# Post-mix normalisation: a warm-up square root on the scalar engine and a later place for the vector engine's last early feed-forward weight split

A Trainium2 kernel in raw Bass, reviewed for correctness before it was run.

## The reference

~~~python
import math
import jax, jax.numpy as jnp
from jax import lax
import numpy as np
D_MODEL = 1024
BATCH = 1
SEQ = 512
DEPTH = 1
DEC_BATCH = 8
DEC_SEQ = 4
PAST_LEN = 4096
PAGE_SIZE = 128
H_RET = 4
DK_RET = D_MODEL // H_RET
DV_RET = 2 * DK_RET
D_RET_QK = H_RET * DK_RET
D_RET_V = H_RET * DV_RET
RET_CHUNK = 128
ROPE_BASE = 10000.0
GN_EPS = 1e-5
D_RNN = 1536
RNN_BLOCK = 128
N_RNN_BLOCKS = D_RNN // RNN_BLOCK
CONV_W = 4
LRU_C = 8.0
D_FF = -(-8 * D_MODEL // (3 * 256)) * 256
RMS_EPS = 1e-6
IN_WIDTHS = (D_RET_QK, D_RET_QK, D_RET_V, D_RET_V, D_RNN, D_RNN)
N_IN = sum(IN_WIDTHS)
SPLITS = tuple(int(s) for s in np.cumsum(IN_WIDTHS)[:-1])
kernel_name = "retnet_rglru_parallel_gated_decoder_step"
def rmsnorm(x, w):
    xf = x.astype(jnp.float32)
    y = xf * lax.rsqrt(jnp.mean(xf * xf, axis=-1, keepdims=True) + RMS_EPS)
    return (y * w.astype(jnp.float32)).astype(x.dtype)
def apply_rope(x, pos):
    half = x.shape[-1] // 2
    inv = ROPE_BASE ** (-jnp.arange(half, dtype=jnp.float32) / half)
    ang = pos.astype(jnp.float32)[:, None] * inv[None, :]
    cos = jnp.cos(ang)[None, :, None, :]
    sin = jnp.sin(ang)[None, :, None, :]
    x1, x2 = x[..., :half], x[..., half:]
    return jnp.concatenate([x1 * cos - x2 * sin, x1 * sin + x2 * cos], axis=-1)
def retention_log_gamma():
    return jnp.log(1.0 - 2.0 ** (-5.0 - jnp.arange(H_RET, dtype=jnp.float32)))
def retention_chunk(q, k, v, s, lg):
    C = q.shape[1]
    idx = jnp.arange(C, dtype=jnp.float32)
    diff = idx[:, None] - idx[None, :]
    causal = diff >= 0
    decay = jnp.where(causal[None], jnp.exp(jnp.where(causal, diff, 0.0)[None] * lg[:, None, None]), 0.0)
    scores = jnp.einsum('bihd,bjhd->bhij', q, k) * decay[None]
    intra = jnp.einsum('bhij,bjhe->bihe', scores, v)
    q_dec = jnp.exp((idx + 1.0)[:, None] * lg[None, :])
    cross = jnp.einsum('bihd,bhde->bihe', q, s) * q_dec[None, :, :, None]
    k_dec = jnp.exp((C - 1.0 - idx)[:, None] * lg[None, :])
    s_new = jnp.exp(C * lg)[None, :, None, None] * s + jnp.einsum('bjhd,bjhe->bhde', k * k_dec[None, :, :, None], v)
    return intra + cross, s_new
def retention(q, k, v, s0):
    B, T, H, _ = q.shape
    lg = retention_log_gamma()
    C = RET_CHUNK if T % RET_CHUNK == 0 else T
    n = T // C
    def to_chunks(t):
        return t.reshape(B, n, C, H, t.shape[-1]).swapaxes(0, 1)
    def step(s, qkv):
        qc, kc, vc = qkv
        o, s = retention_chunk(qc, kc, vc, s, lg)
        return s, o
    s_last, o = lax.scan(step, s0, (to_chunks(q), to_chunks(k), to_chunks(v)))
    return o.swapaxes(0, 1).reshape(B, T, H, -1), s_last
def causal_conv(xr, buf, w, b):
    xc = jnp.concatenate([buf, xr], axis=1)
    T = xr.shape[1]
    y = b
    for j in range(CONV_W):
        y = y + xc[:, j:j + T] * w[j]
    return y, xc[:, -(CONV_W - 1):]
def rg_lru(xc, h0, w_a, b_a, w_x, b_x, lru_param):
    B, T, _ = xc.shape
    xb = xc.reshape(B, T, N_RNN_BLOCKS, RNN_BLOCK)
    r = jax.nn.sigmoid(jnp.einsum('btnd,nde->btne', xb, w_a.astype(jnp.float32)).reshape(B, T, D_RNN) + b_a.astype(jnp.float32))
    i = jax.nn.sigmoid(jnp.einsum('btnd,nde->btne', xb, w_x.astype(jnp.float32)).reshape(B, T, D_RNN) + b_x.astype(jnp.float32))
    log_a = -LRU_C * r * jax.nn.softplus(-lru_param.astype(jnp.float32))
    a = jnp.exp(log_a)
    beta = jnp.sqrt(-jnp.expm1(2.0 * log_a))
    bterm = beta * (i * xc)
    bterm = bterm.at[:, 0].add(a[:, 0] * h0)
    def combine(left, right):
        al, bl = left
        ar, br = right
        return al * ar, ar * bl + br
    _, h = lax.associative_scan(combine, (a, bterm), axis=1)
    return h, h[:, -1]
def hybrid_layer(x, c, pos, s_ret, h_rnn, conv_buf, p):
    dt = x.dtype
    f32 = jnp.float32
    B, T, _ = x.shape
    mod = (jax.nn.silu(c) @ p['w_ada'] + p['b_ada'])[:, None, :]
    sh1, sc1, g1, sh2, sc2, g2 = jnp.split(mod, 6, axis=-1)
    h = rmsnorm(x, p['norm_pre_mix']) * (1 + sc1) + sh1
    q, k, v, g, xr, gr = jnp.split(h @ p['w_in'], SPLITS, axis=-1)
    q = apply_rope(q.astype(f32).reshape(B, T, H_RET, DK_RET), pos)
    k = apply_rope(k.astype(f32).reshape(B, T, H_RET, DK_RET), pos) * (DK_RET ** -0.5)
    v = v.astype(f32).reshape(B, T, H_RET, DV_RET)
    o, s_new = retention(q, k, v, s_ret.astype(f32))
    mu = jnp.mean(o, axis=-1, keepdims=True)
    var = jnp.mean(jnp.square(o - mu), axis=-1, keepdims=True)
    o = (o - mu) * lax.rsqrt(var + GN_EPS)
    ret_y = (o.reshape(B, T, D_RET_V) * p['ret_gn_w'].astype(f32) * jax.nn.silu(g.astype(f32))).astype(dt)
    branch_ret = ret_y @ p['w_br_ret']
    xconv, conv_new = causal_conv(xr, conv_buf.astype(dt), p['conv_w'], p['conv_b'])
    hseq, h_last = rg_lru(xconv.astype(f32), h_rnn.astype(f32), p['w_rg_a'], p['b_rg_a'], p['w_rg_x'], p['b_rg_x'], p['lru_param'])
    rnn_y = (hseq * jax.nn.gelu(gr.astype(f32))).astype(dt)
    branch_rnn = rnn_y @ p['w_br_rnn']
    gates = jax.nn.sigmoid((h @ p['w_mgate'] + p['b_mgate']).astype(f32)).astype(dt)
    ga, gb = jnp.split(gates, 2, axis=-1)
    mixed = (ga * branch_ret + gb * branch_rnn) @ p['w_out']
    x = x + g1 * rmsnorm(mixed, p['norm_post_mix'])
    h2 = rmsnorm(x, p['norm_pre_ffn']) * (1 + sc2) + sh2
    fg, fu = jnp.split(h2 @ p['w_ffn_in'], 2, axis=-1)
    ff = (jax.nn.silu(fg) * fu) @ p['w_ffn_out']
    x = x + g2 * rmsnorm(ff, p['norm_post_ffn'])
    return x, s_new, h_last, conv_new
def setup_inputs(seed: int = 0) -> dict:
    key = jax.random.key(seed)
    ks = jax.random.split(key, 32)
    f32 = jnp.float32
    def nrm(k, shape, scale):
        return jax.random.normal(k, shape, f32) * scale
    u = jax.random.uniform(ks[20], (DEPTH, D_RNN), f32, 0.9, 0.999)
    s = u ** (1.0 / LRU_C)
    lru_param = jnp.log(s) - jnp.log1p(-s)
    return {
        'x_prompt': nrm(ks[0], (BATCH, SEQ, D_MODEL), 1.0),
        'x_sample': nrm(ks[1], (DEC_BATCH, DEC_SEQ, D_MODEL), 1.0),
        'state_ret': nrm(ks[2], (DEPTH, DEC_BATCH, H_RET, DK_RET, DV_RET), 0.3),
        'state_rnn_h': nrm(ks[3], (DEPTH, DEC_BATCH, D_RNN), 0.5),
        'state_rnn_conv': nrm(ks[4], (DEPTH, DEC_BATCH, CONV_W - 1, D_RNN), 1.0),
        'c_prompt': nrm(ks[5], (BATCH, D_MODEL), 1.0),
        'c_sample': nrm(ks[6], (DEC_BATCH, D_MODEL), 1.0),
        'w_ada': nrm(ks[7], (DEPTH, D_MODEL, 6 * D_MODEL), D_MODEL ** -0.5),
        'b_ada': nrm(ks[8], (DEPTH, 6 * D_MODEL), 0.02),
        'norm_pre_mix': 1.0 + nrm(ks[9], (DEPTH, D_MODEL), 0.02),
        'norm_post_mix': 1.0 + nrm(ks[10], (DEPTH, D_MODEL), 0.02),
        'norm_pre_ffn': 1.0 + nrm(ks[11], (DEPTH, D_MODEL), 0.02),
        'norm_post_ffn': 1.0 + nrm(ks[12], (DEPTH, D_MODEL), 0.02),
        'w_in': nrm(ks[13], (DEPTH, D_MODEL, N_IN), D_MODEL ** -0.5),
        'ret_gn_w': 1.0 + nrm(ks[14], (DEPTH, D_RET_V), 0.02),
        'w_br_ret': nrm(ks[15], (DEPTH, D_RET_V, D_MODEL), D_RET_V ** -0.5),
        'conv_w': nrm(ks[16], (DEPTH, CONV_W, D_RNN), CONV_W ** -0.5),
        'conv_b': nrm(ks[17], (DEPTH, D_RNN), 0.02),
        'w_rg_a': nrm(ks[18], (DEPTH, N_RNN_BLOCKS, RNN_BLOCK, RNN_BLOCK), RNN_BLOCK ** -0.5),
        'b_rg_a': nrm(ks[19], (DEPTH, D_RNN), 0.02),
        'w_rg_x': nrm(ks[21], (DEPTH, N_RNN_BLOCKS, RNN_BLOCK, RNN_BLOCK), RNN_BLOCK ** -0.5),
        'b_rg_x': nrm(ks[22], (DEPTH, D_RNN), 0.02),
        'lru_param': lru_param,
        'w_br_rnn': nrm(ks[23], (DEPTH, D_RNN, D_MODEL), D_RNN ** -0.5),
        'w_mgate': nrm(ks[24], (DEPTH, D_MODEL, 2 * D_MODEL), D_MODEL ** -0.5),
        'b_mgate': nrm(ks[25], (DEPTH, 2 * D_MODEL), 0.02),
        'w_out': nrm(ks[26], (DEPTH, D_MODEL, D_MODEL), D_MODEL ** -0.5),
        'w_ffn_in': nrm(ks[27], (DEPTH, D_MODEL, 2 * D_FF), D_MODEL ** -0.5),
        'w_ffn_out': nrm(ks[28], (DEPTH, D_FF, D_MODEL), D_FF ** -0.5),
    }
def reference(x_prompt, x_sample, state_ret, state_rnn_h, state_rnn_conv, c_prompt, c_sample,
              w_ada, b_ada, norm_pre_mix, norm_post_mix, norm_pre_ffn, norm_post_ffn,
              w_in, ret_gn_w, w_br_ret, conv_w, conv_b, w_rg_a, b_rg_a, w_rg_x, b_rg_x,
              lru_param, w_br_rnn, w_mgate, b_mgate, w_out, w_ffn_in, w_ffn_out):
    pos_p = jnp.arange(SEQ, dtype=jnp.int32)
    pos_s = PAST_LEN + jnp.arange(DEC_SEQ, dtype=jnp.int32)
    xp, xs = x_prompt, x_sample
    rp, rs, hp, hs, cp, cs = [], [], [], [], [], []
    for l in range(DEPTH):
        p = dict(w_ada=w_ada[l], b_ada=b_ada[l], norm_pre_mix=norm_pre_mix[l], norm_post_mix=norm_post_mix[l],
                 norm_pre_ffn=norm_pre_ffn[l], norm_post_ffn=norm_post_ffn[l], w_in=w_in[l], ret_gn_w=ret_gn_w[l],
                 w_br_ret=w_br_ret[l], conv_w=conv_w[l], conv_b=conv_b[l], w_rg_a=w_rg_a[l], b_rg_a=b_rg_a[l],
                 w_rg_x=w_rg_x[l], b_rg_x=b_rg_x[l], lru_param=lru_param[l], w_br_rnn=w_br_rnn[l],
                 w_mgate=w_mgate[l], b_mgate=b_mgate[l], w_out=w_out[l], w_ffn_in=w_ffn_in[l], w_ffn_out=w_ffn_out[l])
        s0 = jnp.zeros((BATCH, H_RET, DK_RET, DV_RET), jnp.float32)
        h0 = jnp.zeros((BATCH, D_RNN), jnp.float32)
        b0 = jnp.zeros((BATCH, CONV_W - 1, D_RNN), x_prompt.dtype)
        xp, s_p, h_p, c_p = hybrid_layer(xp, c_prompt, pos_p, s0, h0, b0, p)
        xs, s_s, h_s, c_s = hybrid_layer(xs, c_sample, pos_s, state_ret[l], state_rnn_h[l], state_rnn_conv[l], p)
        rp.append(s_p.astype(state_ret.dtype)); rs.append(s_s.astype(state_ret.dtype))
        hp.append(h_p.astype(state_rnn_h.dtype)); hs.append(h_s.astype(state_rnn_h.dtype))
        cp.append(c_p.astype(state_rnn_conv.dtype)); cs.append(c_s.astype(state_rnn_conv.dtype))
    return (xp, xs, jnp.stack(rp), jnp.stack(rs), jnp.stack(hp), jnp.stack(hs), jnp.stack(cp), jnp.stack(cs))
_drawn_inputs = setup_inputs
def setup_inputs(seed=0):
    import zlib
    import numpy as np
    out = dict(_drawn_inputs(seed))
    spreads = {}
    factors = {'norm_pre_mix': 3.263,
     'norm_post_mix': 5.113,
     'norm_pre_ffn': 13.121,
     'norm_post_ffn': 23.748,
     'ret_gn_w': 6.015,
     'b_rg_a': 21.615,
     'b_rg_x': 7.283,
     'b_mgate': 8.0}
    for name, (base, spread) in spreads.items():
        noise = np.random.default_rng([zlib.crc32(name.encode()), seed]).standard_normal(out[name].shape)
        drawn = base * np.exp(spread * noise) if base else spread * noise
        out[name] = __import__('jax').numpy.asarray(drawn.astype(out[name].dtype))
    for name, factor in factors.items():
        out[name] = (out[name] * factor).astype(out[name].dtype)
    return out
~~~

## The kernel before

This version passed the check below.

Parts that the change does not touch are left out, as marked.

~~~python
from contextlib import ExitStack
import math
import numpy as np
import concourse.bass as bass
from concourse import mybir
ALU = mybir.AluOpType
ACT = mybir.ActivationFunctionType
F32 = mybir.dt.float32
F32R = mybir.dt.float32r
P = 128
D = 1024
KD = D // P
SEQ = 512
NB = 8
TS = 4
NS = NB * TS
T = SEQ + NS
HALF = T // 2
NSEQ = 1 + NB
PAST = 4096
H = 4
DK = 256
DV = 512
DR = 1536
NR = DR // P
FF = 2816
NF = FF // P
JT = SEQ // P
ET = DV // P
GN_EPS = 1e-5
RMS_EPS = 1e-6
GELU_C = 2.0 * math.sqrt(2.0 / math.pi)
VEC = {}
# ... lines 34 to 39 left out
NVEC = _at
FIRST_VEC = VEC["n_post"][0]
GROUPS = 4
CON = {}
# ... lines 44 to 48 left out
NCON = _at
FIRST_CON = CON["kdec"][0]
RAW = 2
STATES = 4
ADA_RING = 13
ADA_EARLY = 3
RING = 3
AHEAD = 2
COLS = 1024
ADA_BLOCKS = 6
FIRST_BLOCKS = 2
ADA_COLS = COLS // GROUPS
ROWS = 32
def gamma(h):
    return float(np.float32(1.0) - np.float32(2.0) ** np.float32(-5.0 - h))
class Plan:
# ... lines 65 to 80 left out
    def add_slab(self, key, cols):
        self.slab[key] = len(self.slabs)
        kind = "early" if key[0] in ("fg", "fu") and key[1] < EARLY else "raw"
        mine = self.kinds.setdefault(kind, [])
        self.place.append((kind, len(mine)))
# ... lines 86 to 113 left out
LAST_PARTS = (slice(0, 352), slice(352, T))
HELD = tuple(range(KD - RING, KD))
EARLY = 3
SQUARES = KD + KD + len(HELD) + KD + 1
FO_PARTS = (8, 7, 7)
LAST_TILES = (slice(0, 3), slice(3, 6), slice(6, KD))
FIRST = 4
PAIRS = NF - FIRST
PRODUCTS = 7
BLOCK = KD // 2 * P
# ... lines 124 to 136 left out
NORMALISE_AFTER = [("v", 2), ("v", 3), ("k", 0)]
# ... lines 138 to 142 left out
GATE_TILES = {1: (0,), 4: (1,), 7: (2,), 10: (3,), NR - 1: (4, 5, 6, 7)}
BN_PARTS = (NR // 2, NR // 2)
# ... lines 145 to 157 left out
def make_plan():
# ... lines 159 to 237 left out
    for m in range(KD):
        br_tile(H - 1, m)
    early = [(name, n) for n in range(EARLY) for name in ("fg", "fu")]
    for m in range(KD):
        pl.add_slab(("wo", m, "w", 0), KD * P)
# ... lines 243 to 254 left out
    for half in range(2):
        for n in range(EARLY):
            pl.add_halves([("fg", n, half), ("fu", n, half)])
            for name in ("fg", "fu"):
                pl.step((name, n, "w", 0), (name, n, half))
    for n in range(EARLY, FIRST):
        pl.whole(("fg", n), 1, [KD])
        pl.whole(("fu", n), 1, [KD])
    pl.banks_before = list(pl.uses)
    for m in range(KD - 1):
# ... lines 265 to 275 left out
def slab_source(w, key):
# ... lines 277 to 289 left out
    if kind == "wo":
        return w["w_out"][key[1]]
    if kind in ("fg", "fu"):
        return w["w_fin"][key[1], 0 if kind == "fg" else 1]
    off = sum(FO_PARTS[:key[3]]) * P
    return w["w_fo"][key[1], :, off:off + FO_PARTS[key[3]] * P]
def hybrid_layer_kernel(nc, w, out):
# ... lines 297 to 300 left out
    with ExitStack() as top:
        def sem(name):
            return top.enter_context(nc.semaphore(name))
        def sb(ctx, name, shape, dt=F32):
            return ctx.enter_context(nc.sbuf_tensor(name, shape, dt))
        ps = top.enter_context(nc.psum_tensor("ps", [P, 8, 512], F32))
# ... lines 307 to 319 left out
        gate2 = sb(top, "gate2", [P, KD, NSEQ])
        eps_rms = sb(top, "eps_rms", [P, 1])
        eps_gn = sb(top, "eps_gn", [P, 1])
        c4 = sb(top, "c4", [P, NR])
# ... lines 324 to 402 left out
        xr_ = sb(norm, "x_res", [P, KD, T])
        sqn = sb(norm, "sqn", [P, 2, T])
        rsn = sb(norm, "rsn", [P, T])
        roots_of = sb(norm, "roots_of", [P, 2, (LAST_PARTS[0].stop - LAST_PARTS[0].start) // GROUPS])
# ... lines 407 to 411 left out
        early = ExitStack()
        sb(early, "first_a_hi", [P, EARLY * T])
        early_hi = sb(early, "early_hi", [P, 2 * EARLY, COLS], F32R)
        early_raw0 = sb(early, "early_raw0", [P, 4, COLS])
        sb(early, "first_a_lo", [P, (NF + EARLY) * T - EARLY * T - (2 * EARLY + 4) * COLS])
        early_lo = sb(early, "early_lo", [P, 2 * EARLY, COLS], F32R)
        early_raw1 = sb(early, "early_raw1", [P, 2, COLS])
        early.close()
# ... lines 420 to 432 left out
        raw_in = [sem(f"raw_in{i}") for i in range(RAW)]
        early_in = [sem(f"early_in{i}") for i in range(2 * EARLY)]
        cosin_in, dec_in, xres_in = sem("cosin_in"), sem("dec_in"), sem("xres_in")
        s_loaded = [sem(f"s_loaded{i}") for i in range(STATES)]
# ... lines 437 to 502 left out
        def took_half(key):
            return took(pl.half_tile[key][0])
        last_plain = pl.slab[("fu", FIRST - 1, "w", 0)]
        def place_of(slab):
            return (pl.ringed.index(last_plain) + 1 + slab) % RING
# ... lines 508 to 532 left out
        def product_banks(p):
            if p % 2:
                return 4, 5, 6
            first, second = (2 * (pl.tile[(name, FIRST - 1)] % 2) for name in ("fg", "fu"))
            return first, first + 1, second
        def products_until(p, n):
            return PRODUCTS * p + n
        def a_count(n):
            return 2 * EARLY + max(n - EARLY + 1, 0)
        def cols_of(half):
            return slice(half * HALF, (half + 1) * HALF)
        NORMS = {("post", 0): cols_of(0), ("pre2", 0): cols_of(0), ("post", 1): cols_of(1), ("pre2", 1): cols_of(1),
# ... lines 545 to 621 left out
        def _(sp):
# ... lines 623 to 676 left out
            for h in range(H):
# ... lines 678 to 680 left out
                sp.dma_start(dec[:], w["dec"][h]).then_inc(dec_in, 16)
            load_to(pl.slab[("wo", KD - 2 * EARLY, "w", 0)])
            sp.wait_ge(mix_ready, KD)
            states_stored(sp)
            sp.dma_start(xr_[:], w["x"]).then_inc(xres_in, 16)
            load_to(pl.slab[("fu", EARLY, "w", 0)])
            sp.wait_ge(x1_ready, 2 * KD)
            sp.dma_start(out["y"], xr_[:]).then_inc(x1_stored, 16)
# ... lines 689 to 722 left out
        def _(pe):
# ... lines 724 to 1064 left out
            for half in range(2):
                for n in range(EARLY):
                    both = [(name, n, half) for name in ("fg", "fu")]
                    for key in both:
                        claim_half(key)
                    for k in range(KD):
                        if (half, n, k) == (0, EARLY - 1, 0):
                            add_squares(1, range(0, KD - 2))
                        if (half, n, k) == (0, EARLY - 1, 3):
                            add_squares(1, range(KD - 2, KD))
                        if (half, n, k) == (0, 1, 1):
                            spread_factors(("post", 1))
                        if (half, n, k) == (0, EARLY - 1, 5):
                            spread_factors(("pre2", 1))
                        if n == 0:
                            pe.wait_ge(h_ready, KD * (1 + half) + k + 1)
                        for key in both:
                            mm = half_step(key, k)
                            if k == KD - 1:
                                mm.then_inc(multiplied, 1)
            for n in range(EARLY, FIRST):
                project(("fg", n), [KD], h_hi, h_lo)
                project(("fu", n), [KD], h_hi, h_lo)
            def product(bank, block, name, add=False):
                for k in range(KD // 2):
# ... lines 1090 to 1095 left out
            for p in range(PAIRS):
# ... lines 1097 to 1106 left out
                if p == 0:
                    wait_took(pe, ("fu", FIRST - 1))
                    pe.wait_ge(x_ready, 1)
                pe.wait_ge(blocks_ready, 4 * p + 2)
# ... lines 1111 to 1150 left out
            pe.wait_ge(sq_ready, SQUARES)
            quarter_sums(dst, sqn[:, (KD - 1) % 2, cols], quarter(("post2", 1)), False, True).then_inc(full, 1)
            spread_factors(("post2", 1))
        @block.scalar
        def _(act):
# ... lines 1156 to 1158 left out
            A = nc.scalar.activation
            def split_to(s):
                while nxt[0] <= s and nxt[0] < len(pl.slabs):
                    i = nxt[0]
# ... lines 1163 to 1172 left out
            def ahead(key, part=0):
                split_to(pl.slab[(*key, "w", part)] + AHEAD)
            def evacuate(key, dst, func=ACT.Copy, **kw):
                wait_tile(act, key)
# ... lines 1177 to 1186 left out
            def std(key, half, dst, n, eps):
                wait_full(act, (*key, half))
                b = pl.bank[(*key, half)][0]
                cols = cols_of(half)
                do(A(dst[:, cols], ps[:, b, 0:cols.stop - cols.start], ACT.Sqrt, bias=eps[:, 0:1], scale=1.0 / n),
                   *freed((*key, half)), wait=False)
            def roots_of_part(key):
                wait_full(act, key)
                do(A(quarter_roots(key), ps[:, pl.bank[key][0], 0:quarter(key)], ACT.Sqrt, bias=eps_rms[:, 0:1],
                     scale=1.0 / D), *freed(key), wait=False)
            def square_input(i):
# ... lines 1198 to 1209 left out
            act.wait_ge(eps_ready, 1)
            do(A(halves(rs_in[:]), ps[:, 6:8, 0:HALF], ACT.Sqrt, bias=eps_rms[:, 0:1], scale=1.0 / D), std_ready,
               wait=False)
            for b in range(FIRST_BLOCKS):
                act.wait_ge(block_done, KD * (b + 1))
                do(A(ada_row0[:, b, :], ps[:, (2, 7)[b], 0:ADA_COLS], ACT.Copy), row_ready, wait=False)
                split_to(pl.slab[(("xr", "gr")[b], 0, "w", 0)])
                hi_of_first(b)
            def gates(n):
# ... lines 1219 to 1231 left out
            def roots(tiles):
                for n in tiles:
                    do(A(ee[:, n % 2, :], rr[:, n % 2, :], ACT.Exp, scale=c2n[:, n:n + 1]), e_ready, wait=False)
                for n in tiles:
                    do(A(su[:, n % 2, :], uu[:, n % 2, :], ACT.Sqrt), su_ready, wait=False)
            def modulation_rows(b):
                act.wait_ge(late_used, KD * (b - FIRST_BLOCKS + 1))
# ... lines 1239 to 1272 left out
            for m in range(KD):
                split_to(pl.slab[("bn", m, "w", 1)] + AHEAD)
                if m % 2:
                    modulation_rows(FIRST_BLOCKS + m // 2)
# ... lines 1277 to 1335 left out
                    for d in range(2):
                        if h:
                            act.wait_ge(f_stored[d], 16 * h)
                        turned(("fs", h, d), f_out[:, d, :], spare(("fs", h, d)))
                        wait_freed(act, ("fs", h, d))
                        act.dma_start(out["rp"][h, d * P:(d + 1) * P, :], f_out[:, d, :]).then_inc(f_stored[d], 16)
                elif name == "p3":
                    turned(("os7", h), os_tok, ps[:, 7, :])
                elif name == "mean":
                    gn_squares(h - 1)
            rnn_memory_free(act)
            act.wait_ge(last_saved, NR)
            for h in range(H):
                after = retention_units(h)
                for name, i in head_tiles(h):
                    if name == "br":
                        split_to(pl.slab[("br", h - 1, i // 2, "w")] + AHEAD)
                    else:
                        ahead((name, h, i))
                        evacuate_head(name, h, i)
                    for u in after.get((name, i), ()):
                        unit(h, u)
            for m in range(KD):
                ahead(("ga", m))
                if m == 0:
                    act.wait_ge(v3_ready, ET * H)
                    act.wait_ge(k3_ready, H)
                if m == 6:
                    act.wait_ge(r_ready, ET * H)
                evacuate(("ga", m), gate_a(m), ACT.Sigmoid, bias=vcol("b_ga", m))
                if m == 0:
                    unit(H, "mean")
                if m == 2:
                    unit(H, "var")
            for m in range(KD):
                split_to(pl.slab[("br", H - 1, m // 2, "w")] + AHEAD)
                act.wait_ge(mixed, m + 1)
                do(A(h_hi[:, m, :], acc[:, m, :], ACT.Copy), mix_hi_ready, wait=False)
            def gated(name, m, gate, added):
                t = out_tile((name, m))
                wait_tile(act, (name, m))
                if added:
                    act.wait_ge(sq_added, added)
                do(A(halves(sqn[:, m % 2, :]), t, ACT.Square), sq_ready, wait=False)
                do(A(mo[:, m, 0:HALF], t[:, 0, :], ACT.Copy, scale=gate[:, m, 0:1]), wait=False)
                do(A(mo[:, m, HALF:SEQ], t[:, 1, 0:SEQ - HALF], ACT.Copy, scale=gate[:, m, 0:1]), wait=False)
                do(A(mo[:, m, SEQ:T], t[:, 1, SEQ - HALF:HALF], ACT.Copy), *took((name, m)), wait=False)
            def gated_half(name, m, half, t, gate, added, read):
                wait_tile(act, (name, m, half))
                act.wait_ge(sq_added, added)
                do(A(sqn[:, m % 2, cols_of(half)], t, ACT.Square), sq_ready, wait=False)
                if half == 0:
                    do(A(mo[:, m, 0:HALF], t, ACT.Copy, scale=gate[:, m, 0:1]), *read, wait=False)
                    return
                do(A(mo[:, m, HALF:SEQ], t[:, 0:SEQ - HALF], ACT.Copy, scale=gate[:, m, 0:1]), wait=False)
                do(A(mo[:, m, SEQ:T], t[:, SEQ - HALF:HALF], ACT.Copy), *read, wait=False)
            def held_tile(m, half):
                key = ("wo", m, half)
                pair, side = pl.half_tile[key]
                read = took(pair) if side else (mo_ready, 1) if (m, half) == (KD - 1, 0) else (None, None)
                n = KD - len(HELD)
                added = (m - 2 if m < n + 2 else n) if half == 0 else m - 2 if m < n + 2 else KD - 1
                gated_half("wo", m, half, out_half(key), gate1, added, read)
            def square_of_sum(half, k):
                act.wait_ge(x1_ready, KD * half + k + 1)
                do(A(x1_sq[:, k, :], xr_[:, k, cols_of(half)], ACT.Square), xsq_ready, wait=False)
            def hi_of_second(half, k):
                act.wait_ge(h_scaled, KD * half + k + 1)
                do(A(h_hi[:, k, prompt_of(half)], mo[:, k, prompt_of(half)], ACT.Identity, bias=mod[:, 3 * KD + k, 0:1]),
                   h_hi_ready, wait=False)
            def keep(half):
                at = prompt_of(half)
                for k in range(KD):
                    act.wait_ge(h_ready, KD * (1 + half) + k + 1)
                    do(A(mo[:, k, at], mo[:, k, at], ACT.Identity, bias=mod[:, 3 * KD + k, 0:1]), h_kept, wait=False)
            def silu_half(n, half):
                wait_tile(act, ("fg", n, half))
                if n >= 2:
                    act.wait_ge(a_ready, EARLY * half + n - 1)
                do(A(a_tmp[:, n % 2, cols_of(half)], out_half(("fg", n, half)), ACT.Silu), half_gated, wait=False)
            act.wait_ge(mix_ready, KD)
            states_stored(act)
            for m in range(KD - len(HELD)):
                split_to(pl.slab[("wo", m + 2, "w", 0)])
                gated("wo", m, gate1, max(m - 2, 1) if m >= 2 else 0)
            split_to(pl.slab[("wo", KD - 1, "w", 0)])
            for m in HELD:
                held_tile(m, 0)
            roots_of_part(("post", 0))
            split_to(pl.slab[("fu", EARLY - 1, "w", 0)])
            x1 = iter(range(KD))
            for m, n in zip(HELD, (2, 3, 3)):
                held_tile(m, 1)
                for _ in range(n):
                    square_of_sum(0, next(x1))
            roots_of_part(("pre2", 0))
            roots_of_part(("post", 1))
            for k in range(KD):
                hi_of_second(0, k)
            silu_half(0, 0)
            keep(0)
            for k in range(KD):
                square_of_sum(1, k)
            silu_half(1, 0)
            roots_of_part(("pre2", 1))
            for k in range(KD):
                hi_of_second(1, k)
            silu_half(2, 0)
            def plain_ahead(key):
                split_to(min(pl.slab[(*key, "w", 0)] + AHEAD, last_plain))
            def hi_of_sum(i):
                act.wait_ge(x_summed, i + 1)
                name = ("XC", "XB", "XA", "XD")[i]
                do(A(x_block(None, x_hi, name), x_block(None, mo, name), ACT.Copy), x_hi_ready, wait=False)
            plain_ahead(("fg", EARLY))
            silu_half(0, 1)
            keep(1)
            act.wait_ge(x1_stored, 16)
            hi_of_sum(0)
            hi_of_sum(1)
            silu_half(1, 1)
            hi_of_sum(2)
            hi_of_sum(3)
            silu_half(2, 1)
            def hi_of_blocks(p, slab):
                if p == PAIRS:
                    split_to(last_plain + 1 + slab)
                    return
                u, loaded = p % 2, 16 * (p // 2 + 1)
                if slab == 0:
                    act.wait_ge(a11_in[u], loaded)
                elif slab == 1:
                    act.wait_ge(s1_added[u], loaded)
                    act.wait_ge(s3_added[u], loaded)
                elif slab == 2:
                    act.wait_ge(sums_ready, p + 1)
                else:
                    act.wait_ge(a22_in, 16 * (p + 1))
                if p:
                    act.wait_ge(product_done, products_until(p - 1, 4 + slab))
                elif slab < 3:
                    act.wait_ge(multiplied, pl.slab_end[pl.ringed[pl.ringed.index(last_plain) + 1 + slab - RING]])
                else:
                    act.wait_ge(multiplied, pl.tile_end[("fu", FIRST - 1)])
                do(A(blocks_to(w_hi, h_hi, slab), blocks_from(p, slab), ACT.Copy), blocks_hi, wait=False)
            def copy_part(p, i, product):
                act.wait_ge(product_done, products_until(p, product))
                if p:
                    act.wait_ge(row_made, 3 * (p - 1) + (1, 2, 3, 2)[i])
                q, _, t = product_banks(p)
                do(A(copied(i), ps[:, t if i == 1 else q, 0:HALF], ACT.Copy), part_copied, wait=False)
            def gate_pair(p):
                act.wait_ge(row_made, 3 * p + 3)
                do(A(a_tmp[:, 0, :], a_tmp[:, 0, :], ACT.Silu), half_gated, wait=False)
            def hi_of_gated(p):
                act.wait_ge(pair_gated, p + 1)
                do(A(a_hi[:, FIRST + p, :], a_tmp[:, 0, :], ACT.Copy), a_hi_ready, wait=False)
            for n in range(EARLY, FIRST):
                plain_ahead(("fg", n))
                act.wait_ge(a_ready, EARLY + n - 1 if n >= EARLY + 2 else n + 2)
                evacuate(("fg", n), a_tmp[:, n % 2, :], ACT.Silu)
                plain_ahead(("fu", n))
                if n == FIRST - 1:
                    hi_of_blocks(0, 0)
                    hi_of_blocks(0, 1)
            for p in range(PAIRS):
                if p < 1:
                    hi_of_blocks(p, 2)
                if p:
                    gate_pair(p - 1)
                hi_of_blocks(p, 3)
# ... lines 1507 to 1517 left out
            for m in range(KD - 1):
                ahead(("fo", m), 2)
                gated("fo", m, gate2, KD + max(m - 2, 1) if m >= 2 else 0)
                if m == 0:
                    do(A(sqn[:, 1, 0:1], eps_rms[:, 0:1], ACT.Sqrt), wait=False)
            ahead(("fo", KD - 1), 2)
            last = KD - 1
            for part, cols in enumerate(LAST_PARTS):
                t, end = out_part(part), min(cols.stop, SEQ)
                wait_tile(act, ("fo", last, part))
                act.wait_ge(sq_added, KD + KD - 3)
                do(A(sqn[:, last % 2, cols], t, ACT.Square), sq_ready, wait=False)
                do(A(mo[:, last, cols.start:end], t[:, 0:end - cols.start], ACT.Copy, scale=gate2[:, last, 0:1]),
                   *((None, None) if part else (mo_ready, 2)), wait=False)
# ... lines 1532 to 1536 left out
        def _(dve):
            own = Own(dve, dve_step)
            do = own.done
            V = nc.vector
            nxt = [0]
            def split_to(s):
                while nxt[0] <= s and nxt[0] < len(pl.slabs):
                    i = nxt[0]
# ... lines 1545 to 1550 left out
            def ahead(key, part=0):
                split_to(pl.slab[(*key, "w", part)] + AHEAD)
            def split_x(hi, lo, x, signal):
                do(V.tensor_copy(hi, x))
# ... lines 1555 to 1562 left out
            do(V.memset(c_rows[:], 0.0), rows_clear)
            do(V.memset(eps_rms[:], RMS_EPS))
            do(V.memset(eps_gn[:], GN_EPS), eps_ready)
            dve.wait_ge(sig_c, 1)
# ... lines 1567 to 1587 left out
            def first_input(part):
# ... lines 1589 to 1598 left out
                for k in range(ks.start, ks.stop + 1):
# ... lines 1600 to 1603 left out
                    if part and k == ks.start:
                        split_to(pl.slab[("gr", 0, "w", 0)])
                    if k > ks.start:
                        lo_of_input(0, x_in[:, k - 1, :], k - 1)
            split_to(pl.slab[("xr", 0, "w", 0)])
            first_input(0)
            first_input(1)
# ... lines 1611 to 1663 left out
            for m in range(KD):
                split_to(pl.slab[("bn", m, "w", 1)] + AHEAD)
                wait_took(dve, ("gb", m))
                wait_tile(dve, ("bn", m))
# ... lines 1668 to 1727 left out
            def branch(h, m):
                key = ("br", h, m)
                split_to(pl.slab[("br", h, m // 2, "w")] + AHEAD)
                wait_tile(dve, key)
                if h == 0:
# ... lines 1733 to 1739 left out
            def mix_last(m):
                key = ("br", H - 1, m)
                split_to(pl.slab[("br", H - 1, m // 2, "w")] + AHEAD)
                wait_tile(dve, key)
                ga = gate_a(m)
# ... lines 1745 to 1818 left out
                        if u == "sc":
                            decay_scores(h)
                        elif u == "tk":
                            lo_of_keys(h)
                        elif u[0] == "t" and u != "tvs":
                            lo_of_values(h, int(u[2]))
                        elif u[0] == "b":
                            update_state(h, int(u[1]))
                        elif u == "os":
                            add_tiles(h)
                        elif u == "mean":
                            centre(h - 1)
                    if h and (name, i) == ("v", 1):
                        add_squares(h - 1)
                    if h and (name, i) in NORMALISE_AFTER:
                        normalise(h - 1, NORMALISE_AFTER.index((name, i)))
            for m in range(KD):
                ahead(("ga", m))
                if m == 0:
                    centre(H - 1)
                if m == 1:
                    add_squares(H - 1)
                if 2 <= m <= 4:
                    normalise(H - 1, m - 2)
                for k in {5: (0, 1, 2), 6: (3, 4), 7: (5, 6)}.get(m, ()):
                    mix_before(k)
            for m in range(KD):
                if m == KD - 1:
                    mix_before(m)
                mix_last(m)
                if m:
                    lo_of_mix(m - 1)
            lo_of_mix(KD - 1)
            def add_to_norm(ready, m, cols, signal):
                dve.wait_ge(sq_ready, KD + ready)
                a = sqn[:, 0, cols] if m == 1 else rsn[:, cols]
                do(V.tensor_tensor(rsn[:, cols], a, sqn[:, m % 2, cols], ALU.add), signal)
            whole = slice(0, T)
            items = [(m, whole) for m in range(KD - len(HELD))] + [(m, cols_of(half)) for half in range(2) for m in HELD]
            def add_held(half, m):
                i = items.index((m, cols_of(half)))
                add_to_norm(i + 1, m, cols_of(half), norm_summed if m == KD - 1 else sq_added)
            def one_over(*key):
                wait_freed(dve, key)
                r = quarter_roots(key)
                do(V.reciprocal(r, r), inverted)
            def wait_spread(*key):
                dve.wait_ge(spread, number(key) + 1)
            def add_normed(half, k, signal):
                y, x = (t[:, prompt_of(half)] for t in (mo[:, k, :], xr_[:, k, :]))
                do(V.tensor_tensor(y, y, one_over_of(("post", half), prompt_of(half)), ALU.mult))
                do(V.tensor_tensor(x, x, y, ALU.add), signal, wait=False)
            def over_samples(key):
                return one_over_of(key, slice(SEQ, T)).unsqueeze(1).to_broadcast([P, KD, NS])
            def samples_normed():
                y, x = mo[:, :, SEQ:T], xr_[:, :, SEQ:T]
                do(V.tensor_tensor(y, y, over_samples(("post", 1)), ALU.mult))
                do(V.tensor_tensor(x, x, y, ALU.add))
            def second_input(half, between=None):
                at = prompt_of(half)
                for k in range(KD + 1):
                    if k < KD:
                        do(V.scalar_tensor_tensor(mo[:, k, at], xr_[:, k, at], scale2[:, k, 0:1],
                                                  one_over_of(("pre2", half), at), ALU.mult, ALU.mult), h_scaled,
                           wait=False)
                    if between is not None and k == 1:
                        between()
                    if k:
                        dve.wait_ge(h_hi_ready, KD * (1 + half) + k)
                        do(V.scalar_tensor_tensor(h_lo[:, k - 1, at], mo[:, k - 1, at], mod[:, 3 * KD + k - 1, 0:1],
                                                  h_hi[:, k - 1, at].bitcast(F32), ALU.add, ALU.subtract), h_ready)
            def product_half(n, half):
                key = ("fu", n, half)
                t = a_tmp[:, n % 2, cols_of(half)]
                dve.wait_ge(half_gated, EARLY * half + n + 1)
                wait_tile(dve, key)
                do(V.tensor_tensor(t, t, out_half(key), ALU.mult), *took_half(key))
                split_x(a_hi[:, n, cols_of(half)], a_lo[:, n, cols_of(half)], t, a_ready)
            for m, cols in items[0:KD - len(HELD)]:
                split_to(pl.slab[("wo", m + 2, "w", 0)])
                if m:
                    add_to_norm(m + 1, m, cols, sq_added)
            split_to(pl.slab[("wo", KD - 1, "w", 0)])
            for m in HELD:
                add_held(0, m)
            split_to(pl.slab[("fu", EARLY - 1, "w", 0)])
            dve.wait_ge(xres_in, 16)
            dve.wait_ge(mo_ready, 1)
            one_over("post", 0)
            wait_spread("post", 0)
            x1 = iter(range(KD))
            for m, n in zip(HELD, (4, 2, 2)):
                for _ in range(n):
                    add_normed(0, next(x1), x1_ready)
                add_held(1, m)
            one_over("pre2", 0)
            wait_spread("pre2", 0)
            second_input(0)
            one_over("post", 1)
            wait_took(dve, pl.half_tile[("wo", KD - 1, 1)][0])
            do(V.tensor_tensor(all_samples(mo), all_samples(mo), for_samples(gate1), ALU.mult))
            wait_spread("post", 1)
            samples_normed()
            for k in range(KD):
                add_normed(1, k, x1_ready)
                if k == KD // 2:
                    product_half(0, 0)
            hs2 = mo[:, :, SEQ:T]
            do(V.tensor_tensor(all_samples(mo), all_samples(xr_), for_samples(scale2), ALU.mult))
            product_half(1, 0)
            one_over("pre2", 1)
            wait_spread("pre2", 1)
            def samples_of_second():
                do(V.tensor_tensor(hs2, hs2, over_samples(("pre2", 1)), ALU.mult))
                do(V.tensor_tensor(all_samples(mo), all_samples(mo), for_samples(mod[:, 3 * KD:4 * KD, :]), ALU.add))
                do(V.tensor_copy(h_hi[:, :, SEQ:T], hs2))
                do(V.tensor_tensor(h_lo[:, :, SEQ:T], hs2, h_hi[:, :, SEQ:T].bitcast(F32), ALU.subtract))
            second_input(1, samples_of_second)
            product_half(2, 0)
            def plain_ahead(key):
                split_to(min(pl.slab[(*key, "w", 0)] + AHEAD, last_plain))
            def sums_of_input():
                dve.wait_ge(h_kept, 2 * KD)
                b11, b12 = (x_block(None, mo, name) for name in ("XC", "XB"))
                b21, b22 = (x_block(None, mo, name) for name in ("XD", "XA"))
                do(V.tensor_tensor(b11, b11, b12, ALU.subtract), x_summed)
                do(V.tensor_tensor(b12, b22, b12, ALU.subtract), x_summed)
                do(V.scalar_tensor_tensor(b22, b11, -1.0, b22, ALU.mult, ALU.subtract), x_summed)
                do(V.scalar_tensor_tensor(b21, b22, -1.0, b21, ALU.mult, ALU.subtract), x_summed)
            def lo_of_sum(i):
                name = ("XC", "XB", "XA", "XD")[i]
                dve.wait_ge(x_hi_ready, i + 1)
                do(V.tensor_tensor(x_block(None, x_lo, name), x_block(None, mo, name),
                                   x_block(None, x_hi, name).bitcast(F32), ALU.subtract), x_ready)
            def sums_of_weights(p):
                u, loaded = p % 2, 16 * (p // 2 + 1)
                a11, a12 = raw[:, u, 0:BLOCK], raw[:, u, BLOCK:2 * BLOCK]
                s2, s4 = s24_raw[:, 0, :], s24_raw[:, 1, :]
                dve.wait_ge(a11_in[u], loaded)
                dve.wait_ge(s1_added[u], loaded)
                do(V.tensor_tensor(s2, s13_raw[:, u, 0, :], a11, ALU.add))
                do(V.tensor_tensor(s4, s2, a12, ALU.add), sums_ready)
            def lo_of_blocks(p, slab):
                if p == PAIRS:
                    split_to(last_plain + 1 + slab)
                    return
                dve.wait_ge(blocks_hi, 4 * p + slab + 1)
                do(V.tensor_tensor(blocks_to(w_lo, h_lo, slab), blocks_from(p, slab),
                                   blocks_to(w_hi, h_hi, slab).bitcast(F32), ALU.subtract), blocks_ready)
            gate, up = a_tmp[:, 0, :], a_tmp[:, 1, :]
            def first_row(p, half):
                _, s, t = product_banks(p)
                dve.wait_ge(part_copied, 4 * p + (1, 3)[half])
                dve.wait_ge(product_done, products_until(p, (4, 6)[half]))
                do(V.tensor_tensor(gate[:, cols_of(half)], copied((0, 2)[half]), ps[:, (s, t)[half], 0:HALF], ALU.add),
                   row_made)
            def second_row(p):
                dve.wait_ge(part_copied, 4 * p + 4)
                do(V.tensor_tensor(up[:, cols_of(1)], copied(3), copied(1), ALU.add), row_made)
            def gated_pair(p):
                dve.wait_ge(half_gated, 2 * EARLY + p + 1)
                dve.wait_ge(product_done, products_until(p, 7))
                for half in range(2):
                    g = gate[:, cols_of(half)]
                    u = up[:, cols_of(1)] if half else ps[:, product_banks(p)[0], 0:HALF]
                    do(V.scalar_tensor_tensor(g, u, -1.0, g, ALU.mult, ALU.mult), pair_gated if half else banks_read)
            def lo_of_gated(p):
                dve.wait_ge(a_hi_ready, p + 1)
                do(V.tensor_tensor(a_lo[:, FIRST + p, :], gate, a_hi[:, FIRST + p, :].bitcast(F32), ALU.subtract), a_ready)
            def plain_product(n):
                t = a_tmp[:, n % 2, :]
                wait_took(dve, ("fg", n))
                wait_tile(dve, ("fu", n))
                do(V.tensor_tensor(halves(t), halves(t), out_tile(("fu", n)), ALU.mult), *took(("fu", n)))
            def plain_split(n):
                split_x(a_hi[:, n, :], a_lo[:, n, :], a_tmp[:, n % 2, :], a_ready)
            plain_ahead(("fg", EARLY))
            product_half(0, 1)
            sums_of_input()
            product_half(1, 1)
            lo_of_sum(0)
            lo_of_sum(1)
            product_half(2, 1)
            lo_of_sum(2)
            lo_of_sum(3)
            for n in range(EARLY, FIRST):
                plain_ahead(("fg", n))
                plain_ahead(("fu", n))
                if n < FIRST - 1:
                    plain_product(n)
# ... lines 2009 to 2061 left out
        def _(pool):
            own = Own(pool, pool_step)
            do = own.done
            G = nc.gpsimd
# ... lines 2066 to 2164 left out
def constants():
# ... lines 2166 to 2184 left out
    pos = np.concatenate([np.arange(SEQ), np.tile(PAST + np.arange(TS), NB)]).astype(np.float32)
# ... lines 2186 to 2191 left out
def kernel(**inputs):
# ... lines 2193 to 2236 left out
    for name, a in at.items():
        a = np.ascontiguousarray(a)
        arrays[f"in_{name}"] = a
        ins[name] = nc.dram_tensor(f"in_{name}", a.shape, F32, kind="ExternalInput").ap()
    for name, shape in outs.items():
        dst[name] = nc.dram_tensor(f"out_{name}", shape, F32, kind="ExternalOutput").ap()
# ... lines 2243 to 2252 left out
~~~

## The change

The change shortens the stretch between the output projection and the feed-forward input. ScalarE runs a one-column Sqrt right after the first `wo` tile, so that the square-root table is already active when `roots_of_part(("post", 0))` needs it; the `fo` phase already uses the same device. VectorE no longer finishes the early `fg`/`fu` weight splits before the first norm factors. It normalises the first half, forms `x1` and builds the first half of the second input, and only then takes the remaining split.

~~~diff
--- before.py
+++ after.py
@@ -1417,8 +1417,10 @@
             states_stored(act)
             for m in range(KD - len(HELD)):
                 split_to(pl.slab[("wo", m + 2, "w", 0)])
                 gated("wo", m, gate1, max(m - 2, 1) if m >= 2 else 0)
+                if m == 0:
+                    do(A(sqn[:, 1, 0:1], eps_rms[:, 0:1], ACT.Sqrt), wait=False)
             split_to(pl.slab[("wo", KD - 1, "w", 0)])
             for m in HELD:
                 held_tile(m, 0)
             roots_of_part(("post", 0))
@@ -1900,9 +1902,8 @@
                     add_to_norm(m + 1, m, cols, sq_added)
             split_to(pl.slab[("wo", KD - 1, "w", 0)])
             for m in HELD:
                 add_held(0, m)
-            split_to(pl.slab[("fu", EARLY - 1, "w", 0)])
             dve.wait_ge(xres_in, 16)
             dve.wait_ge(mo_ready, 1)
             one_over("post", 0)
             wait_spread("post", 0)
@@ -1913,8 +1914,9 @@
                 add_held(1, m)
             one_over("pre2", 0)
             wait_spread("pre2", 0)
             second_input(0)
+            split_to(pl.slab[("fu", EARLY - 1, "w", 0)])
             one_over("post", 1)
             wait_took(dve, pl.half_tile[("wo", KD - 1, 1)][0])
             do(V.tensor_tensor(all_samples(mo), all_samples(mo), for_samples(gate1), ALU.mult))
             wait_spread("post", 1)
~~~

## The check

The check is the build for the chip, then a run in the instruction-level simulator with its race detector on. The run must end, and the outputs must be finite and agree with the reference within bounds. The ways it can end:

A. it passes
B. a data race: two accesses to the same memory (SBUF, PSUM or DRAM) that nothing orders, a PSUM bank conflict among them
C. a semaphore race: a wait that different increments can meet, or an increment or clear that is not ordered with a wait and can change what the wait sees
D. deadlock or hang: instructions wait on each other for ever, whether the build finds the cycle, the simulator stops, or the run times out
E. NaN or inf turns up in an output or on the way
F. wrong values: finite, but they differ from the reference by more than the check allows
G. a read of memory that was never written or still holds another tile's data, or an access out of bounds
H. the build refuses the kernel: no space, an operand or instruction that the hardware rules do not allow, or a check of the builder such as low-precision accumulation
I. the chip stops the program with an error

## The review, before the run

**DVE split moved: can it close a cycle?** `split_to(pl.slab[("fu", EARLY - 1, "w", 0)])` now follows `second_input(0)`. The risk is that something DVE waits for in between needs those low parts.
- `mo_ready` 1 comes from ACT `held_tile(KD - 1, 0)`, which needs only `wo` slabs. DVE has split those by `split_to(pl.slab[("wo", KD - 1, "w", 0)])`.
- `one_over("post", 0)` needs `roots_of_part(("post", 0))`. ACT issues that before its own early split.
- `add_held(1, m)` needs ACT `held_tile(m, 1)`, which follows ACT's early high parts. Those are copies of loaded raw data, and no visible code makes them wait for DVE's low parts.
- `wait_spread("pre2", 0)` needs PE to spread `pre2` for half 0. PE's first early product waits on `pe.wait_ge(h_ready, KD * (1 + half) + k + 1)`, and `h_ready` comes from `second_input(0)`. That spread must therefore precede every early product.
- `spread_factors(("post", 1))` sits at `(half, n, k) == (0, 1, 1)`, behind the products of n = 0. DVE's wait for it comes after the moved split. This placement does not deadlock.
- `product_half(0, 0)` also comes after the split.

**SP loads.** `load_to(pl.slab[("fu", EARLY, "w", 0)])` reuses the two `raw` slots for `fg` 3 and `fu` 3. Their previous tenants are the last `wo` slabs, which DVE still splits at the old place. The early slabs have six raw places of their own (`early_raw0` 4, `early_raw1` 2), so their late reading holds up no load.

**Early memory.** In floats, `early_hi` and `early_raw0` cover 1632 to 11872 of `a_hi` (22 × 544 = 11968). `early_lo` and `early_raw1` cover 1632 to 9824 of `a_lo`. `product_half` writes only n < 3, below 1632. Index 3 and above is written after `fu` 3 has been multiplied, long after the moved split. The hidden point is whether `x1_sq` or another left-out buffer shares the early raw area. The old split preceded every `x1_ready`, so such an alias would have been covered before. No visible line suggests that sharing.

**Split order.** `nxt` keeps the order, so low parts are signalled in the same sequence. Only program position changes.

**The warm-up write.** `do(A(sqn[:, 1, 0:1], eps_rms[:, 0:1], ACT.Sqrt), wait=False)` writes one column of slot 1. The next writer is the m = 1 Square over all of `sqn[:, 1, :]`, on the same engine. The first DVE reader is `add_to_norm(2, 1, …)`, which waits for `sq_ready` KD + 2. That is the m = 1 Square, so the dummy value is never read. It carries no `sq_ready` increment, so the `KD + ready` and `SQUARES` counts hold.

This write-after-write has no explicit wait and deserves the least trust. In `fo` the next tile depends on a slab that ACT splits after the dummy, which gives a semaphore chain. Here `wo` tile 1 uses weights that were split earlier, so only ACT's program order separates the two. The Trainium skill's PSUM page gives ScalarE a strict FIFO queue. The kernel also already lets a later ACT signal cover earlier unsignalled `mo` writes. A whole-row hi copy lies between the two as well.

**Old contents under `sqn`.** ACT has passed `mix_ready` KD and `states_stored`, and the m = 0 Square wrote the neighbouring slot under the same guards. The write moves ahead by one PE tile only.

**Reads and numerics.** `eps_rms` lives in `top` and was set at the start. Sqrt of 1e-6 is finite. Square and Copy follow a Sqrt in the `fo` phase already. By the Trainium skill's ScalarE activation LUT page, changing table sets costs time, and the back end places the loads. The output arithmetic is unchanged.

**`roots_of` slots and spread banks.** `one_over("post", 1)` still follows `second_input(0)`, so reuse order is unchanged.

Chances: A 0.84, B 0.08, C 0.01, D 0.03, E 0.005, F 0.015, G 0.01, H 0.005, I 0.005.
Forecast: A

## The result

The version failed with a data race.

~~~text
RaceCondition: Single-core race (core 0)
WRITE(sqn) without proper synchronization with prior op WRITE(sqn) which is Activation instruction #450, but this WRITE is only synchronized with Activation instructions through #444.
Prior Instruction I-12655 : ACT Activation out=[dt.float32@sqn_set+544:[[1088, 128], [1, 1]]] in=[dt.float32@eps_rms_set:[[1, 128], [1, 1]], 0, 1, 0] func=ActivationFunctionType.Sqrt  update:S[act_step]++1
Current Instruction I-12662 : ACT Activation wait:S[multiplied]>=138 out=[dt.float32@sqn_set+544:[[1088, 128], [1, 544]]] in=[dt.float32@ps_set+1024:[[4096, 128], [512, 2], [1, 272]], 0, 1, 0] func=ActivationFunctionType.Square  update:S[sq_ready]++1
~~~

## The repair

A later version passed the same check. Against the failing version:

~~~diff
--- before.py
+++ after.py
@@ -1413,19 +1413,19 @@
                 if n >= 2:
                     act.wait_ge(a_ready, EARLY * half + n - 1)
                 do(A(a_tmp[:, n % 2, cols_of(half)], out_half(("fg", n, half)), ACT.Silu), half_gated, wait=False)
             act.wait_ge(mix_ready, KD)
             states_stored(act)
             for m in range(KD - len(HELD)):
                 split_to(pl.slab[("wo", m + 2, "w", 0)])
                 gated("wo", m, gate1, max(m - 2, 1) if m >= 2 else 0)
                 if m == 0:
-                    do(A(sqn[:, 1, 0:1], eps_rms[:, 0:1], ACT.Sqrt), wait=False)
+                    do(A(sqn[:, 1, 0:1], eps_rms[:, 0:1], ACT.Sqrt))
             split_to(pl.slab[("wo", KD - 1, "w", 0)])
             for m in HELD:
                 held_tile(m, 0)
             roots_of_part(("post", 0))
             split_to(pl.slab[("fu", EARLY - 1, "w", 0)])
             x1 = iter(range(KD))
             for m, n in zip(HELD, (2, 3, 3)):
                 held_tile(m, 1)
                 for _ in range(n):
~~~

## Why

The fault is the added ScalarE line `do(A(sqn[:, 1, 0:1], eps_rms[:, 0:1], ACT.Sqrt), wait=False)` in the `wo` loop. It writes column 0 of `sqn` slot 1 and lets ScalarE go on without waiting for that write. The next writer of slot 1 is the Square of the following trip in `gated`, `do(A(halves(sqn[:, m % 2, :]), t, ACT.Square), sq_ready, wait=False)`.

The message fits these two lines. A row of `sqn` is 2 × 544 = 1088 floats, so offset 544 is slot 1. The prior write has a free size of 1, reads `eps_rms` and is a Sqrt. The current write covers all 544 columns and is a whole-tile Square out of two PSUM banks. The first such Square after the added line, in code order, is the one of m = 1. The other Sqrt of this form stands in the `fo` loop. It was in the version that passed, and the repair leaves it alone.

Before the m = 1 Square, `gated` offers two guards.
- `if added: act.wait_ge(sq_added, added)` is skipped. The caller passes `max(m - 2, 1) if m >= 2 else 0`, which is 0 for m = 1. In the version before, slot 1 needed no guard there, because nothing in this loop had written it yet.
- `wait_tile` gives the `wait:S[multiplied]>=138`. It proves only what PE itself had waited for when it finished the tile.

At m = 0, `split_to(pl.slab[("wo", m + 2, "w", 0)])` covers `wo` slabs up to 2, ahead of the Sqrt. Tile 1 uses slab 1, whose high part was therefore made before the Sqrt. Finishing that tile says nothing about the Sqrt. Hence the message: the Sqrt is Activation #450, and the Square is synchronized only through #444.

The `fo` loop has the same line and passes, most likely because its weights come later relative to the Sqrt. A `fo` tile takes three slabs. At m = 0, `ahead(("fo", m), 2)` reaches two slabs past the last one of tile 0, which leaves the third slab of tile 1 to be split at m = 1, after the Sqrt. If the slabs are listed tile by tile, PE cannot finish that tile without a later ScalarE signal, and that signal covers the Sqrt. The order of the `fo` slabs in the plan is left out above.

The repair removes `wait=False` from the added line and changes nothing else. The class `Own` is left out. Its use indicates that the default makes the engine wait for its own step: dependent VectorE operations such as `do(V.tensor_tensor(y, y, ...))` use the default, and the Sqrt already carries `update:S[act_step]++1`. ScalarE then holds back the Square until the Sqrt has completed. That is a real order between the two writes, so the repair cures the race; it is not merely a change that hides it from the check.

The move of `split_to(pl.slab[("fu", EARLY - 1, "w", 0)])` on VectorE has nothing to do with the fault. It remains in the version that passed.

Another target for the Sqrt, one that nothing else writes, should also remove the race (not run). The evidence does not settle what the wait costs in time, or whether the outputs of the failing version would have differed.

## On a chip

Nothing shown says that it would do harm. ScalarE's queue is strict FIFO, but that alone does not prove that the first write has landed; the Trainium skill's page "VectorE: DVE Perf Modes" reports stale reads between consecutive operations of one engine without a semaphore, but measures no pair of writes on ScalarE. If the two writes did land in reverse, about 0.001 (the root of 1e-6) would replace the first token's squares of tile 1 in the norm sum.

## The review in hindsight

The review found the exact pair of writes and named it as the place that deserves the least trust. It also saw why `fo` is ordered and `wo` is not: "so only ACT's program order separates the two." It still forecast a pass, with 0.08 on the right letter.

The wrong step was the next one: "The Trainium skill's PSUM page gives ScalarE a strict FIFO queue." It let the order of a queue outweigh the missing wait, and did not discuss whether that order shows that the earlier write has finished or whether the race detector accepts it.

The two supporting arguments do not help either. "The kernel also already lets a later ACT signal cover earlier unsignalled `mo` writes" concerns another engine that waits for a later signal, and here no such wait stands before the Square. "A whole-row hi copy lies between the two as well" names an instruction, not a wait.

The code pointed to the answer. `do` takes `wait=False` as an exception, and dependent VectorE operations keep the default, which suggests that the author does not treat program order on one engine as enough. The slot guard `if added:` receives 0 at m = 1, so the reuse of slot 1 was unguarded.

The closing of the deadlock suspicions for the moved split was right; the repaired version keeps that move and passes.

## What to carry to other kernels

When a dummy or warm-up instruction off TensorE writes into a shared buffer, treat it as a full writer and find the semaphore chain (or, on the same engine, an explicit drain) from it to the next reader and the next writer of those bytes, and to it from the accesses before, even on the same engine. Program order on one engine did not satisfy the race detector here. A line copied from another loop brings along neither the waits nor the weight-split distance that made it safe there, so count again which signal the next access really waits for.
